# A change to a kernel

A Trainium2 kernel in raw Bass. Each change is traced through the code before it is run; then its result is given, and at the end why.

## The inputs

From the reference program:

~~~python
D_MODEL = 1024
BATCH = 1
SEQ = 1024
DEPTH = 2
DEC_BATCH = 8
DEC_SEQ = 8
PAST_LEN = 512
PAGE_SIZE = 128
N_MIXERS = 2
N_GDN = (DEPTH + 1) // 2
N_NSA = DEPTH // 2
GDN_HEADS = 8
GDN_DK = 128
GDN_DV = 128
GDN_CONV = 4
GDN_CHUNK = 64
GDN_QKV = GDN_HEADS * (2 * GDN_DK + GDN_DV)
GDN_IN = GDN_QKV + GDN_HEADS * GDN_DV + 2 * GDN_HEADS
NSA_HEADS = 16
NSA_KV_GROUPS = 2
NSA_HPG = NSA_HEADS // NSA_KV_GROUPS
NSA_DH = 64
NSA_KV_DIM = NSA_KV_GROUPS * NSA_DH
CMP_LEN = 32
CMP_STRIDE = 16
CMP_HID = 256
SEL_BLOCK = 64
SEL_TOP = 16
WINDOW = 512
Q_BLOCK = 128
NSA_IN = NSA_HEADS * NSA_DH + 6 * NSA_KV_DIM + 3 * NSA_HEADS
D_FF = ((-(-8 * D_MODEL // 3) + 255) // 256) * 256
RMS_EPS = 1e-6
L2_EPS = 1e-6
NEG_BIG = -1e30
kernel_name = 'hybrid_gdn_nsa_decoder_step'
~~~

The reference program's inputs, by name, type and shape:

~~~text
x_prompt: float32 [1, 1024, 1024]
x_sample: float32 [8, 8, 1024]
cache_nsa_kv: float32 [1, 40, 128, 4, 2, 64]
cache_nsa_win: float32 [1, 8, 512, 2, 2, 64]
state_gdn: float32 [1, 8, 8, 128, 128]
state_gdn_conv: float32 [1, 8, 3, 3072]
page_table: int32 [8, 4]
norm1_w: float32 [2, 1024]
norm2_w: float32 [2, 1024]
final_norm_w: float32 [1024]
gdn_w_in: float32 [1, 1024, 4112]
gdn_conv_w: float32 [1, 4, 3072]
gdn_A_log: float32 [1, 8]
gdn_dt_bias: float32 [1, 8]
gdn_norm_w: float32 [1, 128]
gdn_w_out: float32 [1, 1024, 1024]
nsa_w_in: float32 [1, 1024, 1840]
nsa_pe_k: float32 [1, 32, 64]
nsa_pe_v: float32 [1, 32, 64]
nsa_cmp_w1_k: float32 [1, 2048, 256]
nsa_cmp_w2_k: float32 [1, 256, 64]
nsa_cmp_w1_v: float32 [1, 2048, 256]
nsa_cmp_w2_v: float32 [1, 256, 64]
nsa_w_out: float32 [1, 1024, 1024]
ffn_w_in: float32 [2, 1024, 5632]
ffn_w_out: float32 [2, 2816, 1024]
~~~

## The kernel

This version passes the check below. Parts that the changes do not touch are left out, as marked.

~~~python
from contextlib import ExitStack
import numpy as np
import concourse.bass as bass
from concourse import mybir
F32 = mybir.dt.float32
I32 = mybir.dt.int32
ALU = mybir.AluOpType
ACT = mybir.ActivationFunctionType
AX = mybir.AxisListType
ds = bass.ds
P = 128
D = 1024
KD = D // P
TP = 1024
NB, TS = 8, 8
NS = NB * TS
NT = TP + NS
HG = 8
# ... lines 19 to 24 left out
DH = 64
NPG = 4
NPHYS = 40
NCMP = 63
# ... lines 29 to 32 left out
CONST = {}
# ... lines 34 to 39 left out
        CONST[name] = (sum(c.shape[1] for c in cols), a.shape[1])
# ... lines 41 to 76 left out
def open_core(nc, ctx, io):
# ... lines 78 to 82 left out
    def sb(name, cols):
        return ctx.enter_context(nc.sbuf_tensor(name, [P, cols], F32))
    c.ct = sb("consts", NCONST)
# ... lines 86 to 98 left out
    c.ps = ctx.enter_context(nc.psum_tensor("ps", [P, 4096], F32))
# ... lines 100 to 103 left out
def const(c, name):
    o, w = CONST[name]
    return c.ct[:, o:o + w]
def take(c, cols):
    a = c.work[:, c.at:c.at + cols]
    c.at += cols
    assert c.at <= c.W, c.at
    return a
def bank(c, b, n=1):
    return c.ps[:, 512 * b:512 * (b + n)]
# ... lines 114 to 124 left out
def sems(nc, ctx, c, *names):
    c.n += 1
    new = [nc.alloc_semaphore(f"{n}_{c.n}") for n in names]
    c.open_sems += new
    return new
# ... lines 130 to 137 left out
    rows = take(c, 9 * D).rearrange("p (t d) -> p t d", t=9)
# ... lines 139 to 141 left out
        ld, ldc, tr, ev, zero, cpy = sems(nc, ctx, c, "loaded", "consts_loaded", "turned", "evacuated", "zeroed", "zero2")
# ... lines 143 to 242 left out
def out_stage(c, nk, src, rhs, wbuf, wl, issued, p, after=None, back=None):
# ... lines 244 to 247 left out
        mm0, mm1, free0, free1, last, upd, sqd, added, summed, root, inv, done = sems(
            nc, ctx, c, "tile0_done", "tile1_done", "tile0_taken", "tile1_taken", "last_tile_chunk", "last_rows_updated", "rows_squared",
            "squares_added", "squares_summed", "rooted", "inverted", "normed")
# ... lines 251 to 330 left out
HK = KD // 2
HT = NT // 2
SUB = HT // 2
# ... lines 334 to 361 left out
def ffn_stages(c, layer, pre, before, which, after):
# ... lines 363 to 378 left out
    with ExitStack() as ctx:
# ... lines 380 to 383 left out
        mixed, wmix, wstep, mm, av, dv, pv = sems(
            nc, ctx, c, "tokens_mixed", "weights_mixed", "weights_chain", "product_done", "scalar_done", "vector_done", "hidden_multiplied")
        with nc.Block() as block:
# ... lines 387 to 405 left out
            def _(pe):
# ... lines 407 to 410 left out
                def product(a, n, w, t, first):
                    for k in range(HK):
                        ins = pe.matmul(acc(a, n), w[:, k, :], t[:, k, a * SUB:(a + 1) * SUB], start=(first and k == 0), stop=(k == HK - 1),
                                        skip_group_check=True)
# ... lines 415 to 535 left out
def gate_stage(c):
# ... lines 537 to 545 left out
    rows = take(c, 2 * P)
# ... lines 547 to 638 left out
CONV_STEP = 2
# ... lines 640 to 655 left out
E_Q, E_K, E_V = [[(3 * j + m + 1) * UNIT for m in range(3)] for j in range(3)]
# ... lines 657 to 682 left out
        self.X, self.Y, self.Z = [512 * b for b in banks]
def gdn_stage(c):
# ... lines 685 to 708 left out
    A, B, Dp, E0, E1, S = g0.X, g0.Y, g0.Z, g1.X, g1.Y, g1.Z
# ... lines 710 to 717 left out
    def ps(base, g, k, height=None, width=None):
# ... lines 719 to 734 left out
    with ExitStack() as ctx:
        names = ["parked", "states_loaded", "states_stored", "state_out", "rows_loaded"] + [f"w{j}_loaded" for j in range(2)]
        (parked, s0l, sns, sto, gl, *wl) = sems(nc, ctx, c, *names)
        (made, taken, hist, conv, sil, sqd, rooted, nconv, kq, vz, vt) = sems(
            nc, ctx, c, "unit_projected", "unit_taken", "history_set", "conv_done", "activated", "squared",
            "root_ready", "conv_rows_kept", "key_query_ready", "gate_ready", "values_ready")
        (p1, a1, egr, e2d, e2r, ltr, xrd, p2, zfree, scaled) = sems(
            nc, ctx, c, "turned_products", "tail_keys", "decays_from_start", "differences", "decays", "l_ready", "x_begun",
            "query_key", "scores_kept", "keys_scaled")
# ... lines 744 to 751 left out
        (oc, osq, oss, ort, yd, dc, pc, first_step) = sems(
            nc, ctx, c, "o_copied", "o_squared", "o_summed", "o_rooted", "y_done", "vector_chain", "params_copied", "first_conv_chain")
        with nc.Block() as block:
# ... lines 755 to 800 left out
            def _(pe):
# ... lines 802 to 804 left out
                def bank_free(n, u, peeled):
                    if not peeled:
                        pe.wait_ge(taken, n * UNITS_A_HEAD + u - 1)
                    elif u >= 2:
                        pe.wait_ge(taken, u - 1)
# ... lines 810 to 846 left out
                            pe.transpose(ps(g.Z, g, k, width=P), blk(kT, g, k, P), const(c, "ident"))
# ... lines 848 to 850 left out
                            mm = pe.transpose(ps(g.X, g, k, width=P), blk(vT, g, k, P), const(c, "ident"))
# ... lines 852 to 919 left out
                    pe.transpose(ps(gs.Z, gs, 0, width=P), blk(kT, gs, 0, P), const(c, "ident"))
                    pe.transpose(ps(gs.Y, gs, 0, width=P), blk(vT, gs, 0, P), const(c, "ident")).then_inc(s1, 1)
# ... lines 922 to 944 left out
                def recurrence(i, fill):
# ... lines 946 to 948 left out
                    for k in range(NC):
# ... lines 950 to 959 left out
                        pe.matmul(c.ps[:, B:B + P], blk(xt, g, k % 4), tok(bv, g, k % 4), start=True, stop=True,
                                  skip_group_check=True).then_inc(ur, 1)
# ... lines 962 to 964 left out
                        pe.matmul(c.ps[:, Dp:Dp + P], tok(kt, g, k % 4), us, start=True, stop=True,
                                  skip_group_check=True).then_inc(dsr, 1)
# ... lines 967 to 990 left out
            def _(act):
# ... lines 992 to 1030 left out
                def log(n, j, m):
# ... lines 1032 to 1034 left out
                    act.activation(rq[j][:, o:o + cnt], unit_acc(u, m), ACT.Ln, bias=const(c, "eps_dk" if j == 0 else "eps"),
                                   scale=float(P) if j == 0 else 1.0).then_inc(taken, 1)
# ... lines 1037 to 1039 left out
                def head(i, more):
# ... lines 1041 to 1047 left out
                    turn = Turn(events, more)
# ... lines 1049 to 1121 left out
            def _(dve):
# ... lines 1123 to 1127 left out
                def conv_tap(n, j, t, settle, first=False):
# ... lines 1129 to 1141 left out
                    ins = dve.scalar_tensor_tensor(out=ys, in0=sview(of, t, TS), scalar=tap, in1=ys, op0=ALU.mult, op1=ALU.add)
# ... lines 1143 to 1149 left out
                def head(i, more):
                    n_chain = [0]
                    def settle(ins):
                        n_chain[0] += 1
                        ins.then_inc(dc, 1)
                        dve.wait_ge(dc, i * CHAIN + n_chain[0])
                    turn = Turn([(E[2] + CONV_STEP * t, lambda j=j, t=t: conv_tap(i + 1, j, t, settle))
# ... lines 1157 to 1177 left out
                        settle(dve.tensor_tensor(grp(xt, g), mask("ident", g), grp(xt, g), ALU.subtract))
# ... lines 1179 to 1197 left out
                    def scale(g, up):
                        dve.wait_ge(egr, i + 1)
                        dve.tensor_tensor(cols(kT, g, P), cols(kT, g, P), cols(eg, g, P), ALU.mult)
                        dve.tensor_tensor(cols(qT, g, P), cols(qT, g, P), cols(eg, g, P), ALU.mult).then_inc(up, 1)
# ... lines 1202 to 1217 left out
                            settle(dve.tensor_tensor(blk(xt, gs, 0), const(c, "ident")[0:NS, 0:NS], blk(xt, gs, 0), ALU.subtract))
# ... lines 1219 to 1264 left out
                    for b in range(NB):
                        ins = dve.scalar_tensor_tensor(out=sn[:, b * P:(b + 1) * P], in0=s0[:, b * P:(b + 1) * P], scalar=eb[:, b:b + 1],
# ... lines 1267 to 1292 left out
            def _(pool):
# ... lines 1294 to 1310 left out
                def head(i, more):
                    turn = Turn([(E[2], lambda j=j: conv_edges(i + 1, j, False)) for j, E in ((0, E_Q), (1, E_K), (2, E_V))], more)
# ... lines 1313 to 1341 left out
    with ExitStack() as ctx:
        back, tr, ev, st_, ow0, ow1 = sems(nc, ctx, c, "residual_back", "turned", "evacuated", "conv_stored", "out_w0_loaded", "out_w1_loaded")
# ... lines 1344 to 1370 left out
def final_stage(c, before):
    nc, io = c.nc, c.io
    c.at = 0
    rows = take(c, 9 * D).rearrange("p (t d) -> p t d", t=9)
    jobs = [(t, k) for t in range(9) for k in range(KD)]
    with ExitStack() as ctx:
        tr, ev, st_, normed, summed, root, inv = sems(nc, ctx, c, "turned", "evacuated", "rows_stored", "normed", "squares_summed", "rooted",
# ... lines 1378 to 1418 left out
    a.qTf = take(c, HG * NT)
    a.qT = a.qTf.rearrange("p (k t) -> p k t", k=HG)
    a.kvT = take(c, 6 * NT).rearrange("p (k t) -> p k t", k=6)
    a.rows = take(c, 9 * 6 * P).rearrange("p (t f) -> p t f", t=9)
    a.gates = take(c, 9 * 48).rearrange("p (t f) -> p t f", t=9)
    a.kc = take(c, 320)
    a.vcp = take(c, P)
# ... lines 1426 to 1449 left out
def nsa_project(c, a, pre, before):
# ... lines 1451 to 1456 left out
    NQ, NK = HG // 2, 3
    with ExitStack() as ctx:
# ... lines 1459 to 1462 left out
        with nc.Block() as block:
# ... lines 1464 to 1498 left out
            def _(dve):
# ... lines 1500 to 1510 left out
                with dve.Fori(0, NK) as i:
                    for j in range(2):
                        dve.wait_ge(mmd[j], i + (NQ + 1))
                        for o, n, acc in proj_parts(c, 3 * j):
                            dve.tensor_copy(like(kvf[:, ds((i * 2 + j) * NT + o, n)], acc), acc).then_inc(free[j], 1)
    park = nc.dram_tensor("decode_gates", (NS, 48), F32).ap()
    jobs = [(t, k) for t in range(9) for k in range(6)]
    with ExitStack() as ctx:
        gm, gd, tr, ev, gst, vn, st = sems(nc, ctx, c, "gates_multiplied", "gates_done", "turned", "evacuated",
                                               "gates_parked", "new_rows_placed", "rows_stored")
        with nc.Block() as block:
            @block.sync
            def _(sp):
# ... lines 1524 to 1532 left out
                for b in range(NB):
                    for n, k in enumerate((3, 5)):
                        o = (b * 2 + n) * P
                        sp.dma_start(a.vnew[0:TS, o:o + P], a.rows[b * TS:(b + 1) * TS, 8, k * P:(k + 1) * P]).then_inc(vn, 16)
                sp.dma_start(io["out2"][0, 0].rearrange("(t p) k g d -> p t (k g d)", p=P), a.rows[:, 0:8, 0:512]).then_inc(st, 16)
                sp.dma_start(io["out3"][0].rearrange("b t k g d -> (b t) (k g d)"), a.rows[0:NS, 8, 0:512]).then_inc(st, 16)
                sp.dma_start(io["out4"][0, 0].rearrange("(t p) k g d -> p t (k g d)", p=P), a.rows[:, 4:8, 512:768]).then_inc(st, 16)
                for b in range(NB):
                    sp.dma_start(io["out5"][0, b].rearrange("r k g d -> r (k g d)")[PAST - TS:PAST],
                                 a.rows[b * TS:(b + 1) * TS, 8, 512:768]).then_inc(st, 16)
# ... lines 1543 to 1545 left out
            def _(pe):
# ... lines 1547 to 1553 left out
                for n, (t, k) in enumerate(jobs):
# ... lines 1555 to 1557 left out
                    pe.transpose(bank(c, 1 + n % 7)[0:r, 0:P], a.kvT[:, k, t * P:t * P + r], const(c, "ident")).then_inc(tr, 1)
# ... lines 1559 to 1564 left out
            def _(dve):
                for n, (t, k) in enumerate(jobs):
                    dve.wait_ge(tr, n + 1)
                    r = P if t < 8 else NS
                    dve.tensor_copy(a.rows[0:r, t, k * P:(k + 1) * P], bank(c, 1 + n % 7)[0:r, 0:P]).then_inc(ev, 1)
def compress_stage(c, a):
# ... lines 1571 to 1573 left out
    NW = NPAIR // 8
# ... lines 1575 to 1580 left out
    bias = take(c, 4)
    SLOTS = NB * NPG // 2
    ring = c.xnf[:, 0:SLOTS * 256].rearrange("p (s q f) -> p s q f", s=SLOTS, q=2)
# ... lines 1584 to 1588 left out
    with ExitStack() as ctx:
        wl = sems(nc, ctx, c, *[f"w1_piece{q}_loaded" for q in range(PIECES)])
        pgl = sems(nc, ctx, c, *[f"pages{q}_loaded" for q in range(4)])
        pgs = sems(nc, ctx, c, *[f"pool_pages{q}_loaded" for q in range(4)])
        w2l, pel, tr, kept, pm, bc, hd, om, od = sems(
            nc, ctx, c, "w2_loaded", "positions_loaded", "turned", "pairs_kept", "piece_multiplied", "bias_copied",
            "hidden_done", "out_product", "out_copied")
        with nc.Block() as block:
            def fetch_pages(eng, kind, mine, landed):
                for q in range(4):
                    if kind:
                        eng.wait_ge(tr, 5 + 2 * q)
                    for n in mine:
                        hf, slot = n % 2, 4 * q + n // 2
                        page = eng.value_load(c.pages[0:1, q * 8 + n:q * 8 + n + 1], min_val=0, max_val=NPHYS - 1)
                        eng.dma_start(ring[hf * 64:hf * 64 + 64, slot], pool_d[ds(page, 1), kind].rearrange("o t q f -> (o t) q f")).then_inc(
# ... lines 1605 to 1625 left out
            def _(pe):
                def pairs(kind):
                    pe.wait_ge(pel, 32)
                    for n in range(JOBS):
# ... lines 1630 to 1646 left out
                        mm.then_inc(tr, 1)
# ... lines 1648 to 1666 left out
                for g in range(2):
                    for hf in range(2):
                        mm = pe.matmul(bank(c, 4)[g * DH:(g + 1) * DH, 0:NW], w2[:, 0, hf, :], hid[:, g * 2 + hf, :],
# ... lines 1670 to 1673 left out
                pe.wait_ge(od, 1)
                for n in range(9):
                    m, o = (NCMP, 0) if n == 0 else (NCMPS, 64 + 32 * (n - 1))
                    for g in range(2):
                        r = slice(g * DH, g * DH + m) if n == 0 else slice(0, m)
                        for hf in range(2):
                            mm = pe.matmul(bank(c, 4 + n // 4)[r, (n % 4) * P + g * DH:(n % 4) * P + (g + 1) * DH],
# ... lines 1681 to 1683 left out
            def _(dve):
                def phases(g, first, n):
                    return xp[:, g, :, first // NPH:(first + n) // NPH].rearrange("p h m -> p m h")
                def keep_pairs(kind):
                    if kind:
                        dve.wait_ge(pm, PIECES)
                    for n in range(JOBS):
                        dve.wait_ge(tr, kind * JOBS + n + 1)
# ... lines 1692 to 1700 left out
                def keep_bias(kind):
# ... lines 1702 to 1704 left out
                    for n in range(4):
                        ins = dve.tensor_copy(bias[:, n:n + 1], bank(c, n)[:, NW:NW + 1])
                    ins.then_inc(bc, 1)
                dve.memset(a.vcp, 0.0)
                keep_pairs(0)
                keep_bias(0)
                keep_pairs(1)
                dve.wait_ge(om, 1)
                dve.tensor_copy(a.kc, bank(c, 4)[:, 0:NW]).then_inc(od, 1)
                keep_bias(1)
                dve.wait_ge(om, 2)
                for g in range(2):
                    dve.tensor_copy(a.vcp[g * DH:g * DH + NCMP, g * DH:(g + 1) * DH], bank(c, 4)[g * DH:g * DH + NCMP, g * DH:(g + 1) * DH])
                dve.tensor_copy(a.vcs[0:NCMPS, 0:3 * P], bank(c, 4)[0:NCMPS, P:4 * P])
                dve.tensor_copy(a.vcs[0:NCMPS, 3 * P:7 * P], bank(c, 5)[0:NCMPS, :])
                dve.tensor_copy(a.vcs[0:NCMPS, 7 * P:], bank(c, 6)[0:NCMPS, 0:P]).then_inc(od, 1)
            @block.scalar
            def _(act):
                fetch_pages(act, 0, (2, 3, 4), pgl)
                fetch_pages(act, 1, (2, 3, 4), pgl)
                for kind in range(2):
                    act.wait_ge(bc, kind + 1)
                    if kind:
                        act.wait_ge(om, 1)
                    for n in range(4):
                        ins = act.activation(hid[:, n, :], bank(c, n)[:, 0:NW], ACT.Silu, bias=bias[:, n:n + 1])
                    ins.then_inc(hd, 1)
def prompt_attention(c, a):
# ... lines 1733 to 1752 stand in the diff
    def first_block(i):
        return max(0, i - 4)
    def count(k):
        t, kind, i = steps[k]
        return i + 1 if kind == "s" else i + 1 - first_block(i)
    def buf(k, g):
        return probs[steps[k][1]][steps[k][2] % 2][g]
    def slot(k):
        return 2 * (steps[k][2] % 2) + (steps[k][1] == "w")
    def groups(k):
        if steps[k][1] == "c":
# ... lines 1764 to 1813 stand in the diff
                        m = min(512, n * P - o)
# ... lines 1815 to 1876 stand in the diff
                        scores(k)
                    if 3 <= k:
                        products_of(k - 3)
                    if 2 <= k < NK + 2:
                        turns_of(k - 2)
            @block.vector
            def _(dve):
                chain = [0]
                def settle(ins):
                    chain[0] += 1
                    ins.then_inc(cst, 1)
                    dve.wait_ge(cst, chain[0])
                def gates_of(t, i, br):
                    o = t * 3 + i * 48 + br
                    return gates[:, o:o + 25:24]
                def maxima(k):
                    t, kind, i = steps[k]
# ... lines 1894 to 1909 stand in the diff
                    for g in range(2):
                        dve.wait_ge(ex[g], k + 1)
                    if kind == "c":
                        v = pc.rearrange("p i (g n) -> p g i n", g=2)[:, :, :, 0:NCMP]
                        for g in range(2):
                            ins = dve.tensor_reduce(csum[:, g * QT:(g + 1) * QT], v[:, g], AX.X, ALU.add)
                        settle(ins)
                        settle(dve.reciprocal(csum, csum))
                        settle(dve.tensor_tensor(ccoef.rearrange("p (g i) -> p g i", g=2), csum.rearrange("p (g i) -> p g i", g=2),
                                                 a.gates[:, 0:QT, t * 3:t * 3 + 25:24].rearrange("p i g -> p g i"), ALU.mult))
                        dve.tensor_tensor(ccoef[:, 0:QT + 1:QT], ccoef[:, 0:QT + 1:QT], const(c, "row_has_cmp").to_broadcast([P, 2]),
                                          ALU.mult).then_inc(cf, 1)
                    else:
                        settle(dve.reciprocal(rc[slot(k)], rsum[slot(k)]))
# ... lines 1924 to 1942 stand in the diff
                        maxima(k)
                    if 1 <= k <= NK:
                        coefficients(k - 1)
                    if 2 <= k:
                        keep(k - 2)
            @block.scalar
            def _(act):
                def exps(k):
                    t, kind, i = steps[k]
                    for g in range(2):
                        act.wait_ge(mx[g], k + 1)
                        if kind == "c":
                            v = pc[:, :, g * DH:g * DH + NCMP]
# ... lines 1956 to 1963 stand in the diff
                        act.wait_ge(unit, t * QT + i + 1)
                        act.activation(c.xn[:, t, i * P:(i + 1) * P], bank(c, 7)[:, 0:P], ACT.Copy).then_inc(od, 1)
# ... lines 1966 to 1983 stand in the diff
                    t, kind, i = steps[k]
                    pool.wait_ge(cf, k + 1)
                    if kind == "c":
                        for g in range(2):
                            v = pc[:, :, g * DH:g * DH + NCMP]
                            ins = pool.tensor_tensor(v, v, ccoef[:, g * QT:(g + 1) * QT].rearrange("p (i o) -> p i o", o=1).to_broadcast([P, QT, NCMP]),
# ... lines 1990 to 1996 stand in the diff
    nc, io = c.nc, c.io
    SK = PAST + TS
    spare = a.rows.rearrange("p t f -> p (t f)")
    ring = [spare[:, n * 1024:(n + 1) * 1024].rearrange("p (n f) -> p n f", n=NPG) for n in range(6)]
    kv, wn = ring[0:3], ring[3:6]
    c.at = a.free
    kT = take(c, 2 * PAST)
    qb, knew, kcb, vcb, vnb = [[take(c, n) for _ in range(2)] for n in (NS, 2 * TS, 32, P, 2 * P)]
    pts = [take(c, 512) for _ in range(3)]
    small = [take(c, 12) for _ in range(2)]
    nmax, rsum, rc, coef = [[t[:, 3 * n:3 * n + 3] for t in small] for n in range(4)]
    ob = [take(c, P) for _ in range(2)]
    dead = a.kvT[:, 0:2, :].rearrange("p k t -> p (k t)")
    NPB = 2 * SK + NCMPS
    pb = [dead[:, n * NPB:(n + 1) * NPB] for n in range(2)]
    pool_d = io["cache_nsa_kv"][0].rearrange("n p k g d -> n p (k g d)")
    win_d = io["cache_nsa_win"][0].rearrange("b (n p) k g d -> b p n (k g d)", p=P)
    BL = [("s", n, 128 * n, P) for n in range(4)] + [("s", 4, PAST, TS)]
    BL += [("w", n, SK + TS + 128 * n, P) for n in range(4)] + [("w", 4, SK, TS)] + [("c", 0, 2 * SK, NCMPS)]
    GR = [BL[0:4], BL[4:8], BL[8:11]]
    S0, WNEW, W0, C0 = 1024, 2048 - TS, 2048, 1536 + 64
    RANGE = [(C0, 2 * SK, NCMPS), (S0, 0, SK), (WNEW, SK, SK)]
    with ExitStack() as ctx:
        kl = sems(nc, ctx, c, *[f"pages{n}_loaded" for n in range(3)])
        wl = sems(nc, ctx, c, *[f"window{n}_loaded" for n in range(3)])
        kt_, ktc, qc, sc, mk, mx, ex, cf, tr, ev, ev2, pv, cb, ot, od, vc = sems(
            nc, ctx, c, "keys_turned", "keys_copied", "inputs_copied", "scores_done", "masked", "maxima_ready", "probs_ready", "coefficients",
            "probs_turned", "turned_kept", "last_turned_kept", "outputs_done", "combined", "out_turned", "out_kept", "combine_chain")
        with nc.Block() as block:
            @block.gpsimd
            def _(pool):
                for b in range(NB):
                    if b >= 3:
                        pool.wait_ge(pv, b - 2)
                    for n in range(NPG):
                        page = pool.value_load(c.pages[0:1, b * NPG + n:b * NPG + n + 1], min_val=0, max_val=NPHYS - 1)
                        pool.dma_start(kv[b % 3][:, n, :], pool_d[ds(page, 1), :, 256:512].rearrange("o p f -> p (o f)")).then_inc(kl[b % 3], 16)
# ... lines 2034 to 2040 left out
            def _(pe):
                def keys(b):
# ... lines 2043 to 2046 left out
                    for n in range(NPG):
                        pe.transpose(bank(c, 0)[:, n * P:(n + 1) * P], kv[b % 3][:, n, 0:P], const(c, "ident"))
                    for n in range(NPG):
                        mm = pe.transpose(bank(c, 1)[:, n * P:(n + 1) * P], wn[b % 3][:, n, 0:P], const(c, "ident"))
                    mm.then_inc(kt_, 1)
                def scores(b):
                    q, kn, kc = qb[b % 2], knew[b % 2], kcb[b % 2]
                    if b:
                        pe.wait_ge(ex, b)
                    pe.wait_ge(ktc, b + 1)
                    pe.wait_ge(qc, b + 1)
                    pe.nop(nofuse=True)
                    for n, o in enumerate((S0, W0)):
                        for g in range(2):
                            r = slice(g * DH, (g + 1) * DH)
                            pe.matmul(c.ps[r, o:o + PAST], q[r, :], kT[r, n * PAST:(n + 1) * PAST], start=True, stop=True)
                    for g in range(2):
                        r = slice(g * DH, (g + 1) * DH)
                        pe.matmul(c.ps[r, S0 + PAST:S0 + SK], q[r, :], kn[r, 0:TS], start=True, stop=True)
                        pe.matmul(c.ps[r, WNEW:WNEW + TS], q[r, :], kn[r, TS:2 * TS], start=True, stop=True)
                        mm = pe.matmul(c.ps[r, C0:C0 + NCMPS], q[r, :], kc[r, 0:NCMPS], start=True, stop=True)
                    mm.then_inc(sc, 1)
                def turn(b, x):
                    for m, (kind, n, col, w) in enumerate(GR[x]):
                        mm = pe.transpose(bank(c, 5 + x % 2)[0:w, m * P:(m + 1) * P], pb[b % 2][:, col:col + w], const(c, "ident"))
                    mm.then_inc(tr, 1)
                def products(b, x):
                    for m, (kind, n, col, w) in enumerate(GR[x]):
                        br = "csw".index(kind)
                        for g in range(2):
                            r = slice(g * DH, (g + 1) * DH)
                            if kind == "c":
                                v = vcb[b % 2][0:NCMPS, r]
                            elif n == 4:
                                o = "sw".index(kind) * P + g * DH
                                v = vnb[b % 2][0:TS, o:o + DH]
                            else:
                                v = (kv if kind == "s" else wn)[b % 3][:, n, P + g * DH:P + (g + 1) * DH]
                            mm = pe.matmul(bank(c, 7)[r, br * DH:(br + 1) * DH], pts[x][0:w, m * P + g * DH:m * P + (g + 1) * DH], v,
                                           start=(n == 0), stop=(n == 4 or kind == "c"), skip_group_check=True)
                    return mm
                def out_turned(b):
                    pe.wait_ge(cb, b + 1)
                    pe.nop(nofuse=True)
                    pe.transpose(bank(c, 6)[:, 0:P], ob[b % 2], const(c, "ident")).then_inc(ot, 1)
                keys(0)
                scores(0)
                for b in range(NB):
                    if b + 1 < NB:
                        keys(b + 1)
                    pe.wait_ge(ex, b + 1)
# ... lines 2098 to 2101 left out
                    if b >= 2:
                        pe.wait_ge(od, b - 1)
# ... lines 2104 to 2116 left out
                    products(b, 2).then_inc(pv, 1)
                    if b:
                        out_turned(b - 1)
                pe.wait_ge(od, NB - 1)
                out_turned(NB - 1)
            @block.vector
            def _(dve):
# ... lines 2124 to 2133 left out
                def maxima(b):
# ... lines 2135 to 2138 left out
                    for br, (o, _, n) in enumerate(RANGE):
                        dve.tensor_reduce(nmax[b % 2][:, br:br + 1], c.ps[:, o:o + n], AX.X, ALU.max, negate=True).then_inc(mx, 1)
                def keep(b, x):
                    dve.wait_ge(tr, 3 * b + x + 1)
                    if b:
                        dve.wait_ge(pv, b)
                    ws = [w for *_, w in GR[x]]
                    lo = 0
                    while lo < len(ws):
                        hi = lo
                        while hi < len(ws) and ws[hi] == ws[lo]:
                            hi += 1
                        ins = dve.tensor_copy(pts[x][0:ws[lo], lo * P:hi * P], bank(c, 5 + x % 2)[0:ws[lo], lo * P:hi * P])
                        lo = hi
                    ins.then_inc(ev, 1)
                def coefficients(b):
                    n = b % 2
                    dve.wait_ge(ex, b + 1)
                    dve.reciprocal(rc[n], rsum[n]).then_inc(cf, 1)
                    dve.wait_ge(cf, 2 * b + 1)
                    dve.tensor_tensor(coef[n], rc[n], a.sgates[:, b * 3:b * 3 + 3], ALU.mult).then_inc(cf, 1)
                def combine(b):
# ... lines 2161 to 2163 left out
                    dve.wait_ge(cf, 2 * b + 2)
# ... lines 2165 to 2167 left out
                    dve.tensor_scalar(o[:, 0:DH], acc[:, 0:DH], coef[n][:, 0:1], None, ALU.mult).then_inc(vc, 1)
# ... lines 2169 to 2175 left out
                    dve.tensor_copy(o[:, DH:P], o[:, 0:DH]).then_inc(cb, 1)
                def keep_output(b):
# ... lines 2178 to 2180 left out
                    dve.tensor_copy(xo[DH:P], bank(c, 6)[DH:P, NS:P].rearrange("p (h t) -> p h t", h=HG)).then_inc(od, 1)
# ... lines 2182 to 2196 left out
            def _(act):
                def keys(b):
# ... lines 2199 to 2201 left out
                    act.activation(kT, c.ps[:, 0:1024], ACT.Copy).then_inc(ktc, 1)
                def exps(b):
                    n = b % 2
                    if b >= 2:
                        act.wait_ge(ev2, b - 1)
                        act.wait_ge(cf, 2 * b - 2)
                    act.wait_ge(mx, 3 * b + 3)
                    for br, (o, d, w) in enumerate(RANGE):
                        ins = act.activation(pb[n][:, d:d + w], c.ps[:, o:o + w], ACT.Exp, bias=nmax[n][:, br:br + 1],
                                             accum_out=rsum[n][:, br:br + 1])
                    ins.then_inc(ex, 1)
                def keep_last(b):
# ... lines 2214 to 2216 left out
                    for m, (_, _, _, w) in enumerate(GR[2]):
                        ins = act.activation(pts[2][0:w, m * P:(m + 1) * P], bank(c, 5)[0:w, m * P:(m + 1) * P], ACT.Copy)
# ... lines 2219 to 2227 left out
def nsa_layer(c, pre, before):
# ... lines 2229 to 2237 left out
    def src(m, j):
# ... lines 2239 to 2281 left out
~~~

## The check

Each version is built for the chip and then run in the instruction-level simulator with its race detector on. The run must end, and the outputs must be finite and agree with the reference within bounds. A version can fail by a data race, a semaphore race, a deadlock, NaN or inf, wrong values, a read of memory that it has not written, or a refusal by the build. The simulator fills memory that was never written with NaN and refuses most reads of bytes that still belong to an earlier tile. The race detector takes semaphore waits and drains, with what follows from them, as order. Queue order serves between TensorE's matmuls and transposes, except in the row-tile case below; on another engine it does not order a compute instruction's write after an earlier compute instruction's read, whatever the distance. It also counts as data races, when nothing orders them, two engines on one PSUM bank and 32-partition quadrant, reads included; two matmuls from different row tiles of one tiling mode into one bank and quadrant; and two Pool instructions in which different Q7 cores both read or both write the same 16 partitions, the cores being counted from each operand's start partition. A wait on an engine's compute instruction covers its earlier compute instructions. Most reads of SBUF or PSUM bytes last written under another tensor's name are refused, padding included.

## Change 1, to the kernel above

~~~diff
--- before.py
+++ after.py
@@ -1733,20 +1733,26 @@
     nc = c.nc
     c.at = a.free
     QT = TP // P
-    steps = []
+    BF16 = mybir.dt.bfloat16
+    steps = [(0, "c", None)]
     for t in range(HG):
-        steps.append((t, "c", None))
         for i in range(QT):
-            steps += [(t, "s", i), (t, "w", i)]
+            steps.append((t, "s", i))
+            if i == 2 and t + 1 < HG:
+                steps.append((t + 1, "c", None))
+            steps.append((t, "w", i))
     NK = len(steps)
+    step_of_c = {t: k for k, (t, kind, i) in enumerate(steps) if kind == "c"}
     dead = a.kvT[:, 0:2, :].rearrange("p k t -> p (k t)")
-    pts = [dead[:, n * 512:(n + 1) * 512] for n in range(3)]
-    low = dead[:, 1536:1536 + 3 * P // 2].bitcast(mybir.dt.bfloat16)
-    ident_low, causal_low, far_low = [low[:, n * P:(n + 1) * P] for n in range(3)]
+    RING = 4
+    pts = [dead[:, n * 512:(n + 1) * 512] for n in range(RING)]
+    low = [a.rows[:, n, 2 * P:3 * P].bitcast(BF16) for n in range(4)]
+    ident_low, causal_low, far_low = low[0][:, 0:P], low[0][:, P:2 * P], low[1][:, 0:P]
+    cmp_low = [low[2 + x][:, 0:4 * NCMP] for x in range(2)]
     probs = {"s": [[take(c, TP) for g in range(2)] for _ in range(2)], "w": [[take(c, 5 * P) for g in range(2)] for _ in range(2)]}
     pc = a.rows[:, 0:QT, 4 * P:5 * P]
-    pct = a.rows[:, 0:QT, 0:P]
-    small = take(c, 8 * 2 * 4 + 3 * 16)
+    pcts = [a.rows[:, 0:QT, n * P:(n + 1) * P] for n in range(2)]
+    small = take(c, 4 * 16 + 3 * 16)
     nmax, rsum, rc, coef = [[small[:, 16 * n + 2 * m:16 * n + 2 * m + 2] for m in range(8)] for n in range(4)]
     cmax, csum, ccoef = [small[:, 64 + 16 * n:64 + 16 * (n + 1)] for n in range(3)]
     gates = a.gates.rearrange("p t f -> p (t f)")
@@ -1764,50 +1770,79 @@
             return [[(i, None) for i in range(4 * x, 4 * x + 4)] for x in range(2)]
         bl = [(n, g) for n in range(count(k)) for g in range(2)]
         return [bl[x:x + 4] for x in range(0, len(bl), 4)]
-    TAKER = {0: "v", 1: "v", 2: "a", 3: "a"}
-    turns, kept_v, kept_a = {}, {}, {}
-    nt = nv = na = 0
+    held, freed_by = {}, {}
+    user = [None, None]
+    for k in range(NK):
+        if steps[k][1] != "c" and count(k) > 4:
+            held[k] = (0, 1)
+        else:
+            held[k] = (min((0, 1), key=lambda b: -1 if user[b] is None else user[b]),)
+        freed_by[k] = sorted({user[b] for b in held[k] if user[b] is not None})
+        for b in held[k]:
+            user[b] = k
+    def scores_at(k, g):
+        return c.ps[:, 1024 * g + 512 * held[k][0]:1024 * (g + 1)]
+    order, ring_of, keeper, kept_count = {}, {}, {}, {}
+    taken = {"v": 0, "a": 0}
+    by_order = []
+    nring = 0
     for k in range(NK):
         for x in range(len(groups(k))):
-            nt += 1
-            turns[k, x] = nt
-            if TAKER[x] == "v":
-                nv += 1
-                kept_v[k, x] = nv
-            else:
-                na += 1
-                kept_a[k, x] = na
+            order[k, x] = len(by_order)
+            keeper[k, x] = "va"[len(by_order) % 2]
+            by_order.append((k, x))
+            taken[keeper[k, x]] += 1
+            kept_count[k, x] = taken[keeper[k, x]]
+            if steps[k][1] != "c":
+                ring_of[k, x] = nring
+                nring += 1
+    def turn_bank(k, x):
+        return bank(c, 4 + order[k, x] % 3)
+    def ring(k, x):
+        return pts[ring_of[k, x] % RING]
+    scaled_by_scalar = {}
+    for k in range(NK):
+        scaled_by_scalar[k] = sum(steps[m][1] == "w" for m in range(k + 1))
     with ExitStack() as ctx:
-        low_ready, sc0, sc1, mx0, mx1, ex0, ex1, cst, cf, scaled, tr, kv, ka, unit, od = sems(
+        low_ready, sc0, sc1, mx0, mx1, ex0, ex1, cst, cf, scaled, wscaled, tr, kv, ka, multiplied, unit, od = sems(
             nc, ctx, c, "masks_ready", "scores0_done", "scores1_done", "maxima0_ready", "maxima1_ready", "probs0_ready", "probs1_ready",
-            "chain", "coefficients", "probs_scaled", "group_turned", "group_kept_vector", "group_kept_scalar", "unit_multiplied", "output_kept")
+            "chain", "coefficients", "probs_scaled", "window_probs1_scaled", "group_turned", "group_kept_vector", "group_kept_scalar",
+            "group_multiplied", "unit_multiplied", "output_kept")
         sc, mx, ex = (sc0, sc1), (mx0, mx1), (ex0, ex1)
         with nc.Block() as block:
             @block.tensor
             def _(pe):
+                def bank_free(k, g):
+                    for m in freed_by[k]:
+                        if steps[m][1] == "c":
+                            pe.wait_ge(mx[g], m + 1)
+                        else:
+                            pe.wait_ge(ex[g], m + 1)
                 def scores(k):
                     t, kind, i = steps[k]
                     if kind == "c":
-                        if k:
-                            for g in range(2):
-                                pe.wait_ge(ex[g], k)
+                        for g in range(2):
+                            bank_free(k, g)
+                            for x in range(2):
+                                pe.matmul(scores_at(k, g)[:, x * 4 * NCMP:(x + 1) * 4 * NCMP], ident_low, cmp_low[x], start=True, stop=False,
+                                          skip_group_check=True)
                         pe.nop(nofuse=True)
                         for i in range(QT):
                             for g in range(2):
                                 r = slice(g * DH, (g + 1) * DH)
-                                mm = pe.matmul(c.ps[:, 1024 * g + i * NCMP:1024 * g + (i + 1) * NCMP],
-                                               a.qTf[r, t * NT + i * P:t * NT + (i + 1) * P], a.kc[r, 0:NCMP], start=True, stop=True)
+                                mm = pe.matmul(scores_at(k, g)[:, i * NCMP:(i + 1) * NCMP],
+                                               a.qTf[r, t * NT + i * P:t * NT + (i + 1) * P], a.kc[r, 0:NCMP], start=False, stop=True,
+                                               skip_group_check=True)
                                 if i == QT - 1:
                                     mm.then_inc(sc[g], 1)
                         return
                     w0 = 0 if kind == "s" else first_block(i)
                     n = count(k)
                     for g in range(2):
-                        pe.wait_ge(ex[g], k)
-                        pe.matmul(c.ps[:, 1024 * g + (n - 1) * P:1024 * g + n * P], ident_low, causal_low, start=True, stop=False,
-                                  skip_group_check=True)
+                        bank_free(k, g)
+                        pe.matmul(scores_at(k, g)[:, (n - 1) * P:n * P], ident_low, causal_low, start=True, stop=False, skip_group_check=True)
                         if kind == "w" and i >= 4:
-                            pe.matmul(c.ps[:, 1024 * g:1024 * g + P], ident_low, far_low, start=True, stop=False, skip_group_check=True)
+                            pe.matmul(scores_at(k, g)[:, 0:P], ident_low, far_low, start=True, stop=False, skip_group_check=True)
                     pe.nop(nofuse=True)
                     tile = 2 if kind == "s" else 4
                     for o in range(0, n * P, 512):
@@ -1815,62 +1850,52 @@
                         masked = o + m == n * P or (kind == "w" and i >= 4)
                         for g in range(2):
                             r = slice(g * DH, (g + 1) * DH)
-                            mm = pe.matmul(c.ps[:, 1024 * g + o:1024 * g + o + m], a.qTf[r, t * NT + i * P:t * NT + (i + 1) * P],
+                            mm = pe.matmul(scores_at(k, g)[:, o:o + m], a.qTf[r, t * NT + i * P:t * NT + (i + 1) * P],
                                            a.kvT[r, tile, w0 * P + o:w0 * P + o + m], start=not masked, stop=True, skip_group_check=True)
                             if o + m == n * P:
                                 mm.then_inc(sc[g], 1)
-                def turn(k, x):
-                    t, kind, i = steps[k]
-                    if x == 0:
-                        pe.wait_ge(scaled, k + 1)
-                        pe.nop(nofuse=True)
-                    for m, (n, g) in enumerate(groups(k)[x]):
-                        if kind == "c":
-                            src = pc[:, n, :]
-                        else:
-                            src = buf(k, g)[:, n * P:(n + 1) * P]
-                        mm = pe.transpose(bank(c, 4 + x % 3)[:, m * P:(m + 1) * P], src, const(c, "ident"))
-                    mm.then_inc(tr, 1)
-                def group_ready(k, x):
-                    if TAKER[x] == "v":
-                        pe.wait_ge(kv, kept_v[k, x])
+                def group_kept(k, x):
+                    if keeper[k, x] == "v":
+                        pe.wait_ge(kv, kept_count[k, x])
                     else:
-                        pe.wait_ge(ka, kept_a[k, x])
+                        pe.wait_ge(ka, kept_count[k, x])
                 def turns_of(k):
                     t, kind, i = steps[k]
-                    if kind == "s" and i == 0:
-                        for x in range(2):
-                            group_ready(k - 1, x)
-                    for x in range(min(3, len(groups(k)))):
-                        turn(k, x)
+                    pe.wait_ge(scaled, k + 1)
                     if kind == "w":
-                        pe.matmul(bank(c, 7)[:, 0:P], a.vcp, pct[:, i, :], start=False, stop=False, skip_group_check=True)
-                def products(k, x):
-                    t, kind, i = steps[k]
-                    w0 = 0 if kind == "s" else first_block(i)
-                    col = 3 if kind == "s" else 5
-                    group_ready(k, x)
+                        pe.wait_ge(wscaled, scaled_by_scalar[k])
+                        if i == 0:
+                            for x in range(2):
+                                group_kept(step_of_c[t], x)
                     pe.nop(nofuse=True)
-                    last = x == len(groups(k)) - 1
-                    for m, (n, g) in enumerate(groups(k)[x]):
-                        f = slice(g * DH, (g + 1) * DH)
-                        mm = pe.matmul(bank(c, 7)[f, 0:P], a.rows[:, w0 + n, col * P + g * DH:col * P + (g + 1) * DH],
-                                       pts[x % 3][:, m * P:(m + 1) * P], start=(kind == "s" and n == 0),
-                                       stop=(kind == "w" and n == count(k) - 1), skip_group_check=True)
-                    if last and kind == "w":
-                        mm.then_inc(unit, 1)
+                    for x, gr in enumerate(groups(k)):
+                        if order[k, x] >= 3:
+                            group_kept(*by_order[order[k, x] - 3])
+                        for m, (n, g) in enumerate(gr):
+                            src = pc[:, n, :] if kind == "c" else buf(k, g)[:, n * P:(n + 1) * P]
+                            mm = pe.transpose(turn_bank(k, x)[:, m * P:(m + 1) * P], src, const(c, "ident"))
+                        mm.then_inc(tr, 1)
+                    if kind == "w":
+                        pe.matmul(bank(c, 7)[:, 0:P], a.vcp, pcts[t % 2][:, i, :], start=False, stop=False, skip_group_check=True)
                 def products_of(k):
                     t, kind, i = steps[k]
                     if kind == "c":
                         return
-                    if kind == "s" and k > 2:
+                    if kind == "s" and t * QT + i:
                         pe.wait_ge(od, t * QT + i)
-                    for x in range(min(3, len(groups(k)))):
-                        products(k, x)
-                    if len(groups(k)) > 3:
+                    w0 = 0 if kind == "s" else first_block(i)
+                    col = 3 if kind == "s" else 5
+                    for x, gr in enumerate(groups(k)):
+                        group_kept(k, x)
                         pe.nop(nofuse=True)
-                        turn(k, 3)
-                        products(k, 3)
+                        for m, (n, g) in enumerate(gr):
+                            f = slice(g * DH, (g + 1) * DH)
+                            mm = pe.matmul(bank(c, 7)[f, 0:P], a.rows[:, w0 + n, col * P + g * DH:col * P + (g + 1) * DH],
+                                           ring(k, x)[:, m * P:(m + 1) * P], start=(kind == "s" and n == 0),
+                                           stop=(kind == "w" and n == count(k) - 1), skip_group_check=True)
+                        mm.then_inc(multiplied, 1)
+                    if kind == "w":
+                        pe.nop(nofuse=True).then_inc(unit, 1)
                 pe.wait_ge(low_ready, 1)
                 for k in range(NK + 3):
                     if k < NK:
@@ -1894,16 +1919,13 @@
                     for g in range(2):
                         dve.wait_ge(sc[g], k + 1)
                         if kind == "c":
-                            s = c.ps[:, 1024 * g:1024 * g + QT * NCMP]
-                            o, _ = CONST["cmp_add0"]
-                            settle(dve.tensor_tensor(s, s, c.ct[:, o:o + QT * NCMP], ALU.add))
-                            s3 = s.rearrange("p (i n) -> p i n", i=QT)
+                            s3 = scores_at(k, g)[:, 0:QT * NCMP].rearrange("p (i n) -> p i n", i=QT)
                             m = cmax[:, g * QT:(g + 1) * QT]
                             settle(dve.tensor_reduce(m, s3, AX.X, ALU.max, negate=True))
                             dve.tensor_tensor(pc[:, :, g * DH:g * DH + NCMP], s3, m.rearrange("p (i o) -> p i o", o=1).to_broadcast([P, QT, NCMP]),
                                               ALU.add).then_inc(mx[g], 1)
                         else:
-                            dve.tensor_reduce(nmax[slot(k)][:, g:g + 1], c.ps[:, 1024 * g:1024 * g + count(k) * P], AX.X, ALU.max,
+                            dve.tensor_reduce(nmax[slot(k)][:, g:g + 1], scores_at(k, g)[:, 0:count(k) * P], AX.X, ALU.max,
                                               negate=True).then_inc(mx[g], 1)
                 def coefficients(k):
                     t, kind, i = steps[k]
@@ -1924,19 +1946,24 @@
                         dve.tensor_tensor(coef[slot(k)], rc[slot(k)], gates_of(t, i, 1 if kind == "s" else 2), ALU.mult).then_inc(cf, 1)
                 def keep(k):
                     for x, gr in enumerate(groups(k)):
-                        if TAKER[x] != "v":
+                        if keeper[k, x] != "v":
                             continue
-                        dve.wait_ge(tr, turns[k, x])
+                        dve.wait_ge(tr, order[k, x] + 1)
                         n = len(gr) * P
                         if steps[k][1] == "c":
-                            out = pct[:, 4 * x:4 * x + 4, :]
-                            ins = dve.tensor_copy(out, bank(c, 4 + x % 3).rearrange("p (i n) -> p i n", i=4))
+                            out = pcts[steps[k][0] % 2][:, 4 * x:4 * x + 4, :]
+                            ins = dve.tensor_copy(out, turn_bank(k, x).rearrange("p (i n) -> p i n", i=4))
                         else:
-                            ins = dve.tensor_copy(pts[x % 3][:, 0:n], bank(c, 4 + x % 3)[:, 0:n])
+                            if ring_of[k, x] >= RING:
+                                dve.wait_ge(multiplied, ring_of[k, x] - RING + 1)
+                            ins = dve.tensor_copy(ring(k, x)[:, 0:n], turn_bank(k, x)[:, 0:n])
                         ins.then_inc(kv, 1)
                 dve.tensor_copy(ident_low, const(c, "ident"))
                 dve.tensor_copy(causal_low, const(c, "causal_add"))
                 dve.tensor_copy(far_low, const(c, "far_add"))
+                for x in range(2):
+                    o, _ = CONST[f"cmp_add{4 * x}"]
+                    dve.tensor_copy(cmp_low[x], c.ct[:, o:o + 4 * NCMP])
                 dve.memset(pc[:, :, :].rearrange("p i (g n) -> p i g n", g=2)[:, :, :, NCMP:DH], 0.0).then_inc(low_ready, 1)
                 for k in range(NK + 2):
                     if k < NK:
@@ -1956,8 +1983,28 @@
                             act.activation(v, v, ACT.Exp).then_inc(ex[g], 1)
                         else:
                             n = count(k) * P
-                            act.activation(buf(k, g)[:, 0:n], c.ps[:, 1024 * g:1024 * g + n], ACT.Exp, bias=nmax[slot(k)][:, g:g + 1],
+                            act.activation(buf(k, g)[:, 0:n], scores_at(k, g)[:, 0:n], ACT.Exp, bias=nmax[slot(k)][:, g:g + 1],
                                            accum_out=rsum[slot(k)][:, g:g + 1]).then_inc(ex[g], 1)
+                def scale(k):
+                    if steps[k][1] != "w":
+                        return
+                    act.wait_ge(cf, k + 1)
+                    n = count(k) * P
+                    act.activation(buf(k, 1)[:, 0:n], buf(k, 1)[:, 0:n], ACT.Copy, scale=coef[slot(k)][:, 1:2]).then_inc(wscaled, 1)
+                def keep(k):
+                    for x, gr in enumerate(groups(k)):
+                        if keeper[k, x] != "a":
+                            continue
+                        act.wait_ge(tr, order[k, x] + 1)
+                        n = len(gr) * P
+                        if steps[k][1] == "c":
+                            out = pcts[steps[k][0] % 2][:, 4 * x:4 * x + 4, :]
+                            ins = act.activation(out, turn_bank(k, x).rearrange("p (i n) -> p i n", i=4), ACT.Copy)
+                        else:
+                            if ring_of[k, x] >= RING:
+                                act.wait_ge(multiplied, ring_of[k, x] - RING + 1)
+                            ins = act.activation(ring(k, x)[:, 0:n], turn_bank(k, x)[:, 0:n], ACT.Copy)
+                        ins.then_inc(ka, 1)
                 def output(k):
                     t, kind, i = steps[k]
                     if kind == "w":
@@ -1966,18 +2013,12 @@
                 for k in range(NK + 3):
                     if k < NK:
                         exps(k)
-                    last_in = 3 <= k and len(groups(k - 3)) > 3 and steps[k - 3][1] != "c"
-                    if last_in:
-                        act.wait_ge(tr, turns[k - 3, 3])
-                        gr = groups(k - 3)[3]
-                        act.activation(pts[0][:, 0:len(gr) * P], bank(c, 4)[:, 0:len(gr) * P], ACT.Copy).then_inc(ka, 1)
+                    if 1 <= k <= NK:
+                        scale(k - 1)
                     if 3 <= k:
                         output(k - 3)
                     if 2 <= k < NK + 2:
-                        for x, gr in enumerate(groups(k - 2)):
-                            if x == 2:
-                                act.wait_ge(tr, turns[k - 2, x])
-                                act.activation(pts[2][:, 0:len(gr) * P], bank(c, 6)[:, 0:len(gr) * P], ACT.Copy).then_inc(ka, 1)
+                        keep(k - 2)
             @block.gpsimd
             def _(pool):
                 for k in range(NK):
@@ -1990,7 +2031,7 @@
                                                      ALU.mult)
                     else:
                         n = count(k) * P
-                        for g in range(2):
+                        for g in range(2 if kind == "s" else 1):
                             ins = pool.tensor_scalar(buf(k, g)[:, 0:n], buf(k, g)[:, 0:n], coef[slot(k)][:, g:g + 1], None, ALU.mult)
                     ins.then_inc(scaled, 1)
 def sample_attention(c, a):
~~~

### Trace

1. Hunks in order.
   - Setup: `steps` now starts with `(0,"c",None)` and puts the "c" step of t+1 between "s" and "w" of i=2. `pts` grows to 4 slots in `dead`. The bf16 masks move to `a.rows[:, n, 2P:3P]`, and `cmp_low` is new. `pct` becomes two buffers, and `small` shrinks.
   - Bookkeeping: `held`/`freed_by` give each step bank 0 or 1 of each g's pair. `order`, `keeper` and `ring_of` replace `TAKER`.
   - Semaphores: `wscaled` and `multiplied` are added.
   - PE: the "c" mask is now added by matmul, turns rotate over banks 4 to 6, and `unit` is incremented by a nop.
   - DVE: the `cmp_add0` add is removed, `keep` alternates, and `cmp_low` is filled.
   - ACT: it gains `scale` for g=1 of "w" and its own `keep`. Pool skips g=1 of "w".

2. Space and first writes. `pts` ends at 4*512=2048; `dead` holds 2*NT=2176 columns. `small` is 64+48=112; the last slice is `64+16*2..64+48`, so it fits. Each `low[n]` is 128 fp32, or 256 bf16. `cmp_low` needs 4*63=252, and `ident_low` plus `causal_low` fill 256 exactly. All are written by `dve.tensor_copy` before the `memset` that increments `low_ready`, and PE waits on it. Columns 2P:3P of rows 0 to 3 belong to tile k=2, whose keys are read from `a.kvT[r, 2, ...]` and whose rows are not read here as values (`col` is 3 or 5). `pcts` use columns 0:2P, `pc` 4P:5P. Nothing overlaps.

3. Bank allocation. k=0 "c" takes bank 0; k=1 (s0) takes bank 1; k=2 (w0) takes the older, bank 0, with `freed_by[2]=[0]`. PE then waits `mx[g] >= 1`. The last DVE read of the compressed scores is the subtraction into `pc`, which carries that increment, so bank 0 is free. For s4, count 5, both banks are held, and `freed_by` names both users, each with an `ex` wait. ACT is the last reader of "s"/"w" scores. This holds.

4. Compressed scores. For each g:
   `for x in range(2): pe.matmul(scores_at(k, g)[:, x*4*NCMP:(x+1)*4*NCMP], ident_low, cmp_low[x], start=True, stop=False, ...)`
   With one held bank, x=0 writes columns 0:252 and x=1 writes 252:504, all in the same 2 KiB bank, on all 128 partitions. Do two `start=True` writes in one bank coexist? The Trainium skill, page "PSUM — Partial Sum Buffer", states that a first matmul clears the written-bits of the whole bank in its quadrants, not just its own columns. So:
   - x=0: the bits of 0:512 are cleared, data and bits of 0:252 are set.
   - x=1: the bits of 0:512 are cleared again, data and bits of 252:504 are set. Columns 0:252 keep the mask data with clear bits.
   - Scores i=0 write columns 0:63 with `start=False`: the bits are clear, so the product overwrites the mask. Likewise i=1, 2, 3.
   - Scores i=4 write 252:315: bits set, so the product is added to the mask. Likewise i=5 to 7.

   The mask of query tiles 0 to 3 is lost, in every "c" step and both groups.

5. Does anything restore that mask? DVE `maxima` no longer adds `cmp_add0`; it goes straight to `tensor_reduce(m, s3, ..., negate=True)`. `row_has_cmp` scales only columns 0 and QT of `ccoef`, that is tile i=0, and only per row. It does not remove later columns. Query token 100 should see blocks whose end is at or before it (stride 16, length 32), yet now softmaxes over all 63. Those weights go through `pcts` into `a.vcp` and bank 7. The values are finite and different.

6. Is the clearing modelled? The unchanged "s" path gives a reading: for n=3 `causal_low` starts at columns 256:384, then a single score matmul with `start=not masked`, i.e. False, covers 0:384. Columns 0:256 come out right only if the causal start cleared their bits although it did not write them. The older far mask at 0:128 and causal at 512:640 lie in different banks, so no such pair of starts met in one bank there. The new pair does.

7. Turn banks and ring. s7 has 16 pairs, 4 groups. The fourth turn waits for the group three places earlier in `order`, the first of the same step. Its keeper waits `multiplied >= ring_of-3`, covering earlier products. In PE's iteration j, `products_of(j-3)` precedes `turns_of(j-2)`, so those are already issued. ACT in iteration j runs `exps`, `scale`, `output`, `keep`; `output(j-3)` needs `unit` from products that precede the turns. DVE's `coefficients(j-1)` comes before `keep(j-2)` and supplies `cf` for `scale(j-1)`. No cycle appears.

8. `scale` for "w": ACT waits `cf >= k+1`, which follows both `ex` waits by DVE, then rewrites `buf(k,1)`; Pool does only g=0. PE waits `scaled` and `wscaled` (count of "w" steps through k) before transposing. The next exps into that buffer are ordered through `mx`, `sc` and PE's earlier transposes.

9. `pcts[t%2]`: the "c" of t+1 is kept while units of t still read the other half. The half being rewritten was last read for t-1, before the `tr` increment on PE. `turns_of` "w" i=0 waits for both groups of `step_of_c[t]`. Bank 7: with "c" between s2 and w2, `products_of(s2)` still precedes the `vcp` matmul for w2. This order survives.

10. `pe.nop(nofuse=True).then_inc(unit, 1)` follows the last product. The same skill page says that an increment on a trailing nop is no completion signal, so ACT's read of bank 7 might overlap the matmul on the chip. The check says that a wait on an engine's compute instruction covers its earlier compute instructions, which may cover the nop too. This stays a possible race, dependent on how the detector treats a nop.

11. Weighing. The double start in one bank is a certainty on every schedule: query tiles 0 to 3 attend to compressed blocks of the future, in finite numbers. The nop increment is a lesser chance of a race report. No deadlock or space fault was found. The forecast is wrong values.

Verdict before the run: it gives wrong values (chance of passing: 4 in 100).

### Result

The version failed with a data race.

~~~text
PsumBankConflict: PSUM bank conflict (core 0): Activation READ(ps) and the earlier PE WRITE(ps) both use PSUM bank 7, partitions 0-31, and nothing orders them: the earlier instruction is PE instruction #5477 and engine Activation is only synchronized with PE instructions through #5476.
Prior Instruction I-7390 :  PE Matmult out=[dt.float32@ps_set+3584:[[4096, 64], [1, 128]]] in=[dt.float32@work_set+9216:[[32900, 128], [1, 128]], dt.float32@work_set+15872:[[32900, 128], [1, 64]]] start_tensor_calc=False stop_tensor_calc=True tile_size=(128, 64) tile_position=(0, 0) 
Current Instruction I-14044 : ACT Activation wait:S[unit_multiplied_29]>=1 out=[dt.float32@xn_set:[[8704, 128], [1, 128]]] in=[dt.float32@ps_set+3584:[[4096, 128], [1, 128]], 0, 1, 0] func=ActivationFunctionType.Copy  update:S[output_kept_29]++1
~~~

## Trying a fix

Step 10: PE #5477, a product into bank 7 on `tile_position=(0, 0)`, lies past #5476, the last PE instruction that Activation is synchronized with, its wait for `unit_multiplied_29`>=1 included. `multiplied` sits on the last product, so `output` should wait on its count. Step 4's lost mask needs its second `start` off.

~~~diff
--- before.py
+++ after.py
@@ -1805,8 +1805,8 @@
         scaled_by_scalar[k] = sum(steps[m][1] == "w" for m in range(k + 1))
     with ExitStack() as ctx:
-        low_ready, sc0, sc1, mx0, mx1, ex0, ex1, cst, cf, scaled, wscaled, tr, kv, ka, multiplied, unit, od = sems(
+        low_ready, sc0, sc1, mx0, mx1, ex0, ex1, cst, cf, scaled, wscaled, tr, kv, ka, multiplied, od = sems(
             nc, ctx, c, "masks_ready", "scores0_done", "scores1_done", "maxima0_ready", "maxima1_ready", "probs0_ready", "probs1_ready",
             "chain", "coefficients", "probs_scaled", "window_probs1_scaled", "group_turned", "group_kept_vector", "group_kept_scalar",
-            "group_multiplied", "unit_multiplied", "output_kept")
+            "group_multiplied", "output_kept")
         sc, mx, ex = (sc0, sc1), (mx0, mx1), (ex0, ex1)
         with nc.Block() as block:
@@ -1825,5 +1825,5 @@
                             bank_free(k, g)
                             for x in range(2):
-                                pe.matmul(scores_at(k, g)[:, x * 4 * NCMP:(x + 1) * 4 * NCMP], ident_low, cmp_low[x], start=True, stop=False,
+                                pe.matmul(scores_at(k, g)[:, x * 4 * NCMP:(x + 1) * 4 * NCMP], ident_low, cmp_low[x], start=(x == 0), stop=False,
                                           skip_group_check=True)
                         pe.nop(nofuse=True)
@@ -1895,6 +1895,4 @@
                                            stop=(kind == "w" and n == count(k) - 1), skip_group_check=True)
                         mm.then_inc(multiplied, 1)
-                    if kind == "w":
-                        pe.nop(nofuse=True).then_inc(unit, 1)
                 pe.wait_ge(low_ready, 1)
                 for k in range(NK + 3):
@@ -2009,5 +2007,5 @@
                     t, kind, i = steps[k]
                     if kind == "w":
-                        act.wait_ge(unit, t * QT + i + 1)
+                        act.wait_ge(multiplied, ring_of[k, len(groups(k)) - 1] + 1)
                         act.activation(c.xn[:, t, i * P:(i + 1) * P], bank(c, 7)[:, 0:P], ACT.Copy).then_inc(od, 1)
                 for k in range(NK + 3):
~~~

`multiplied` rises once per product group in `ring_of` order, so the last index plus one covers every product of the unit, and no later PE group is needed. With `start=(x == 0)`, the second mask overwrites cleared bits and leaves the first mask's bits set, so all eight tiles add onto their mask. The wait counts and bank order were retraced without a cycle. Risk remains in later steps that the first race kept from running. Chance of passing: 85 in 100.

The patched version passed the check.

The run confirms that the unit's last `multiplied` count orders ACT's copy after the products; the patched version was not run on a chip. The patch cures the race and adds no order beyond what the copy needs. It gives up only the `unit` semaphore and its nop. The `start=(x == 0)` hunk passed with the other and was not run alone, so the run does not prove that it was needed.

## Why change 1 failed

The deciding rule is on the Trainium skill's page "PSUM — Partial Sum Buffer": a nop is a sequencer instruction, which waits only until earlier instructions are dispatched, so its increment does not show that they completed. The starting kernel was protected by `mm.then_inc(unit, 1)` on the last product itself.

On a chip the increment can fire while the matmul is in flight; by that page such a bank collision gives an error and mostly wrong data for the reader.

The second fault has its rule there too: a matmul with `start=True` clears the written-bits of its whole bank in the quadrants that it writes, and a later `start=False` matmul overwrites where a bit is clear.

The trace in hindsight. Step 10 reached the place and the right page rule, then left it open: "which may cover the nop too". It assumed that a wait on a nop might cover earlier matmuls as a wait on an engine instruction does. The page's own sequence, a matmul and then a nop that increments, is called not safe there, and that would have closed it. Nothing else in the printed code orders the first copy after the last product, so the race was there on every run.

Step 11 ranked it below the mask fault and forecast wrong values, but the race ended the run first. Step 1 also has a slip without effect on the result: `small` does not shrink, since `8 * 2 * 4 + 3 * 16` and `4 * 16 + 3 * 16` are both 112.

Steps 4 to 6 hold by the PSUM page, so the lost mask is likely a second, real fault, though its wrong values were never run alone.

To carry over. When a change moves a semaphore increment from an engine instruction to a trailing nop, check whether another wait or a drain orders the waiting engine's access after that instruction's completion; if none does and the two accesses conflict, it is a race.
